# A change to a kernel

A Trainium2 kernel in Tile. Each change is traced through the code before it is run; then its result is given, and at the end why.

## The inputs

From the reference program:

~~~python
D_MODEL = 1024
BATCH = 1
SEQ = 256
DEPTH = 2
HEAD_DIM = 64
A_HEADS = 8
A_KV = 2
B_HEADS = 8
B_KV = 2
C_HEADS = 16
D_FF = 2816
GRID_W = 64
Q_BLOCK = 128
WINDOW = 128
NA_KH = 8
NA_KW = 16
ROPE_THETA = 10000.0
EPS = 1e-6
EVEN_IN = (A_HEADS + 2 * A_KV + B_HEADS + 2 * B_KV) * HEAD_DIM
EVEN_OUT = (A_HEADS + B_HEADS) * HEAD_DIM
ODD_IN = 3 * C_HEADS * HEAD_DIM
ODD_OUT = C_HEADS * HEAD_DIM
NEG_INF = -1e30
kernel_name = "hybrid_axial_window_neighbourhood_encoder"
_drawn_inputs = setup_inputs
def setup_inputs(seed: int = 0) -> dict:
    key = jax.random.key(seed)
    ks = iter(jax.random.split(key, 32))
    f32 = jnp.float32
    n_even = (DEPTH + 1) // 2
    n_odd = DEPTH // 2
    def w(shape, fan_in):
        return jax.random.normal(next(ks), shape, f32) * (fan_in ** -0.5)
    def gain(shape):
        return 1.0 + 0.1 * jax.random.normal(next(ks), shape, f32)
    return {
        "x": jax.random.normal(next(ks), (BATCH, SEQ, D_MODEL), f32),
        "ffn1_norm": gain((DEPTH, D_MODEL)),
        "ffn1_w_gate": w((DEPTH, D_MODEL, D_FF), D_MODEL),
        "ffn1_w_up": w((DEPTH, D_MODEL, D_FF), D_MODEL),
        "ffn1_w_down": w((DEPTH, D_FF, D_MODEL), D_FF),
        "mix_norm": gain((DEPTH, D_MODEL)),
        "ffn2_norm": gain((DEPTH, D_MODEL)),
        "ffn2_w_gate": w((DEPTH, D_MODEL, D_FF), D_MODEL),
        "ffn2_w_up": w((DEPTH, D_MODEL, D_FF), D_MODEL),
        "ffn2_w_down": w((DEPTH, D_FF, D_MODEL), D_FF),
        "even_w_in": w((n_even, D_MODEL, EVEN_IN), D_MODEL),
        "a_q_norm": gain((n_even, HEAD_DIM)),
        "a_k_norm": gain((n_even, HEAD_DIM)),
        "b_sink": 0.5 * jax.random.normal(next(ks), (n_even, B_HEADS), f32),
        "even_w_out": w((n_even, EVEN_OUT, D_MODEL), EVEN_OUT),
        "odd_w_qkv": w((n_odd, D_MODEL, ODD_IN), D_MODEL),
        "c_rel_bias": 0.1 * jax.random.normal(next(ks), (n_odd, C_HEADS, 2 * NA_KH - 1, 2 * NA_KW - 1), f32),
        "odd_w_out": w((n_odd, ODD_OUT, D_MODEL), ODD_OUT),
        "final_norm": gain((D_MODEL,)),
    }
def setup_inputs(seed=0):
    import zlib
    import numpy as np
    out = dict(_drawn_inputs(seed))
    spreads = {}
    factors = {'a_q_norm': 7.02, 'a_k_norm': 7.752, 'b_sink': 42.889, 'c_rel_bias': 3.317}
    for name, (base, spread) in spreads.items():
        noise = np.random.default_rng([zlib.crc32(name.encode()), seed]).standard_normal(out[name].shape)
        drawn = base * np.exp(spread * noise) if base else spread * noise
        out[name] = __import__('jax').numpy.asarray(drawn.astype(out[name].dtype))
    for name, factor in factors.items():
        out[name] = (out[name] * factor).astype(out[name].dtype)
    return out
~~~

## The kernel

This version passes the check below. Parts that the changes do not touch are left out, as marked.

~~~python
from contextlib import ExitStack
from functools import partial
import numpy as np
import concourse.bass as bass
import concourse.tile as tile
from concourse import mybir
F32 = mybir.dt.float32
F32R = mybir.dt.float32r
BF16 = mybir.dt.bfloat16
U16 = mybir.dt.uint16
AF = mybir.ActivationFunctionType
ALU = mybir.AluOpType
AX = mybir.AxisListType
PSUM = bass.MemoryType.PSUM
P = 128
T = 256
NT = 2
D = 1024
KD = D // P
FF = 2816
HD = 64
GRID_W = 64
ROWS = T // GRID_W
EPS = 1e-6
THETA = 10000.0
NEG = -1e30
SCALE = HD ** -0.5
FF_CHUNKS = [512, 512, 512, 512, 512]
FF_MIXED = 256
DOWN = {
    0: "p0 p1 p2 s3 p4 s5 p6 s7 p8 p10 p9",
    2: "p0 p2 p1 p3 s5 p4 s7 s8 p10 p6 p9",
    3: "p0 p2 s5 s3 p4 s8 p10 p6 p1 p9 p7",
    5: "p3 p0 s2 s5 p4 s1 p9 s7 s8 p6 p10",
}
SILUS = {0: 3, 2: 3, 3: 3, 5: 3}
FIT = {"wp": 7, "sum": 3}
RAWS = 3
RATE = {0: 0.6, 2: 0.68, 3: 0.51, 5: 0.68}
DOWN_RATE = {0: 1.24, 2: 1.38, 3: 1.32, 5: 1.2}
ENDS = {0: [0.43, 0], 2: [0.4, 1], 3: [0.34, 3], 5: [0.26, 2]}
EVEN_RATE = [0.38, 0.48, 0.48, 0.48, 0.5]
ODD_RATE = [0.51, 0.41, 0.51, 0.49, 0.51, 0.39, 0.49, 0.51]
HELD = 2
X_WAIT = 5
R_WAIT = 3
GLU_WAIT = 6
TURN_WAIT = [1, 16]
SUMS_AHEAD = {0: 3, 2: 3, 3: 3, 5: 4}
QUARTERS = {0: 3, 2: 3, 3: 3, 5: 4}
PLACES = {0: 2, 2: 2, 3: 2, 5: 3}
SUMS_WAIT = [8, 2]
SILU_WAIT = [3, 4, 2]
NAT_WAIT = 2
ROPE_WAIT = [3, 3]
KB_WAIT = {
    "a": [8, 7],
    "b": [8, 9],
}
KA_WAITS = [[1, 6], [0, 5]]
QA_WAIT = [9, 9]
ROWS, ROWS_WAIT = 4, 30
BIAS_WAIT, BIAS_GAP = 4, [0, 3]
EVEN_GAP = {
    "a": [2, 2, 2, 2, 2, 2, 2, 2],
    "b": [2, 2, 2, 3, 2, 2, 3, 2],
}
ODD_GAP = [[7, 4, 4, 4, 4, 4, 4, 4], [3, 3, 5, 3, 3, 3, 5, 4]]
EVEN_WAITS = {
    "a": [[2, 3, 4, 0], [0, 3, 3, 1, 1, 1], [2, 3, 4, 0], [0, 3, 3, 1, 1, 0], [2, 3, 2, 0], [0, 3, 3, 1, 0, 0], [3, 4, 3, 0], [1, 3, 3, 1, 3, 0]],
    "b": [[1, 3, 3, 0], [0, 3, 4, 0, 0, 1], [1, 3, 2, 1], [0, 3, 0, 0, 3, 2], [2, 3, 2, 2], [0, 3, 2, 0, 0, 1], [0, 3, 2, 0], [0, 2, 2, 0, 0, 1]],
}
ODD_WAITS = [
    [[2, 4, 5, 4], [4, 5, 5, 3, 1, 2], [2, 4, 5, 4], [2, 5, 5, 3, 3, 2], [2, 4, 5, 4], [2, 6, 3, 3, 1, 2], [2, 4, 7, 4], [2, 4, 6, 3, 0, 2]],
    [[0, 2, 4, 4], [4, 3, 3, 5, 0, 3], [0, 4, 4, 4], [4, 3, 3, 6, 0, 2], [0, 4, 4, 6], [4, 2, 3, 5, 0, 2], [0, 4, 4, 4], [4, 2, 1, 5, 0, 0]],
]
SEVEN = {
    0: {2: 3},
    2: {1: 2, 3: 2},
    3: {1: 2, 3: 2},
    5: {2: 3},
}
AHEAD_RATE = {
    0: 0.81,
    2: 0.62,
    3: 0.55,
    5: 0.6,
}
SEVEN_RATE = {
    0: 1.0,
    2: 1.09,
    3: 1.2,
    5: 1.08,
}
SEVEN_WAIT = {
    0: 22,
    2: 4,
    3: 5,
    5: 6,
}
SEVEN_GAP = {
    0: 2,
    2: 4,
    3: 2,
    5: 3,
}
WARM = 6
FILL = [1, 2]
SQ_WAIT = [4, 8]
AHEAD_START = 8
FIRST = [1, 1, 2, 2, 2]
FILLER = 96
HALF = [slice(0, HD), slice(HD, P)]
ROW = 224
BANKS = {"pj": 2, "s": 3, "o": 1, "tp": 2}
ORDERED = {
    mybir.EngineType.PE, mybir.EngineType.Activation, mybir.EngineType.DVE, mybir.EngineType.SP, mybir.EngineType.Pool
}
class Split:
    def __init__(self, raw, uses, last=False, narrow=False, kind="wp", then=None):
        self.raw, self.last, self.narrow, self.kind, self.then = raw, last, narrow, kind, then
        n = raw.shape[1]
        self.left = sum(uses[i % len(uses)] for i in range(n))
        self.parts, self.made = None, 0
    def step(self):
        return 1 if self.narrow else self.raw.shape[1]
class Piece:
    def __init__(self, split, i):
        self.split, self.i, self.w = split, i, split.raw.shape[-1]
def constants():
    f = np.float32
    def angles(pos, dim):
        inv = f(THETA) ** (-np.arange(0, dim, 2, dtype=f) / f(dim))
        a = pos.astype(f)[:, None] * inv[None, :]
        return np.cos(a), np.sin(a)
    pos = np.arange(T)
    c1, s1 = angles(pos, HD)
    cr, sr = angles(pos // GRID_W, HD // 2)
    cc, sc = angles(pos % GRID_W, HD // 2)
    ax_c = np.concatenate([cr, cr, cc, cc], 1)
    ax_s = np.concatenate([-sr, sr, -sc, sc], 1)
    ro_c = np.concatenate([c1, c1], 1)
    ro_s = np.concatenate([-s1, s1], 1)
    tab = np.stack([ax_c, ax_s, ro_c, ro_s, ro_c * f(SCALE), ro_s * f(SCALE)], 1)
    tab = tab.reshape(NT, P, 6, HD).transpose(1, 0, 2, 3).reshape(P, NT * 6 * HD)
    ident = np.eye(P, dtype=f)
    q = np.arange(P)[:, None]
    k = np.arange(P)[None, :]
    far0 = np.where(k <= q, f(0), f(NEG))
    far1 = np.where(k >= q, f(0), f(NEG))
    col = np.arange(GRID_W)
    start = np.clip(col - 8, 0, GRID_W - 16)
    inside = (col[None, :] >= start[:, None]) & (col[None, :] < start[:, None] + 16)
    near = np.where(inside, f(0), f(NEG))
    near = np.concatenate([near, near], 0)[:, ::-1]
    mats = np.concatenate([ident, near], 1)
    far = np.concatenate([far0, far1], 1)
    return {
        "c_tab": np.ascontiguousarray(tab.astype(f)),
        "c_mats": np.ascontiguousarray(mats.astype(f)),
        "c_far": np.ascontiguousarray(far.astype(f)),
    }
def pairs(stage):
    return [({"p": "plain", "s": "strassen"}[o[0]], int(o[1:])) for o in DOWN[stage].split()]
class Stage:
    def __init__(self, n):
        self.n, self.hT, self.r = n, [[], []], [None, None]
class Trunk:
    def __init__(self, ctx, tc, a, out):
        self.ctx, self.tc, self.nc, self.a, self.out = ctx, tc, tc.nc, a, out
        pool = lambda name, bufs, **kw: ctx.enter_context(tc.tile_pool(name=name, bufs=bufs, **kw))
        self.one = pool("one", 1)
        self.ph = None
        self.raw = pool("raw", RAWS)
        self.wp = pool("wp", FIT["wp"])
        self.two = pool("two", 2)
        self.acc = pool("acc", 1, space=PSUM)
        self.n = 0
        self.rate = RATE[0]
        self.tasks, self.last, self.last_v = [], [], [[], []]
        self.units, self.whole, self.queue, self.due, self.half = self.plan(), [], [], 0, None
        self.live = {kind: 0 for kind in FIT}
        self.ahead = len(FIRST) - RAWS
        self.hts = {}
    def name(self, s):
        self.n += 1
        return f"{s}_{self.n}"
    def bank(self, tag):
        return self.acc.tile([P, 512], F32, tag=tag, name=self.name(tag), bufs=BANKS[tag])
    def t(self, shape, tag, bufs=1, dtype=F32):
        return self.ph.tile(shape, dtype, tag=tag, name=self.name(tag), bufs=bufs)
    def little(self, shape, tag, bufs=1):
        return self.two.tile(shape, F32, tag=tag, name=self.name(tag), bufs=bufs)
    def phase(self, body, *args):
        with self.tc.tile_pool(name=self.name("phase"), bufs=1, reuse_waits="tile") as self.ph:
            body(*args)
    def spawn(self, gen, wait=0):
        task = [wait, gen]
        self.tasks.append(task)
        return task
    def start(self, gen):
        task = self.spawn(gen)
        self.step(task)
        return task
    def step(self, task):
        try:
            task[0] = next(task[1])
        except StopIteration:
            self.tasks.remove(task)
            task[1] = None
    def finish(self, task):
        while task[1] is not None:
            self.tick(False)
    def tick(self, supply=True):
        self.low()
        for task in list(self.tasks):
            task[0] -= 1
            if task[0] <= 0 and task[1] is not None:
                self.step(task)
        if supply:
            self.due += self.rate
            n = self.whole[0].step() if self.whole else 1
            if self.due >= n and self.room():
                self.due = min(self.due - n, n)
                self.supply()
    def room(self):
        if not self.whole:
            return False
        split = self.whole[0]
        return split.made > 0 or self.live[split.kind] < FIT[split.kind]
    def plan(self):
        a = self.a
        def columns(w2d, spans, units=None, kind="narrow"):
            w = sum(n for _, n in spans)
            k = 0
            for nk in units or (4, 4):
                pieces, o = [], 0
                for c0, n in spans:
                    src = w2d[k * P : (k + nk) * P, c0 : c0 + n].rearrange("(k p) n -> p k n", p=P)
                    pieces.append(((slice(0, P), slice(0, nk), slice(o, o + n)), src))
                    o += n
                yield pieces, nk, w, [2], kind
                k += nk
        def ffn(n, l, stage):
            c0 = 0
            for ci, w in enumerate(FF_CHUNKS):
                first = stage == 0 and c0 == 0
                if ci in SEVEN[stage]:
                    for k in range(0, KD, 2):
                        pieces = []
                        for i, name in enumerate(("_w_gate", "_w_up")):
                            src = a[n + name][l][k * P : (k + 2) * P, c0 : c0 + w].rearrange("(k p) n -> p k n", p=P)
                            pieces.append(((slice(0, P), slice(0, 2), slice(i * w, i * w + w)), src))
                        yield pieces, 2, D, [2], "strassen" if k >= KD - 2 * SEVEN[stage][ci] else "wide"
                    c0 += w
                    continue
# ... lines 257 to 265 left out
            for i, (kind, pair) in enumerate(pairs(stage)):
                src = a[n + "_w_down"][l][2 * pair * P : 2 * (pair + 1) * P, :].rearrange("(k p) n -> p k n", p=P)
                uses = [2, 3 if stage == 5 and i >= len(pairs(stage)) - HELD else 2]
                yield [(slice(0, P), src)], 2, D, uses, "wide" if kind == "plain" else kind
        def even():
            w_in, w_out = a["even_w_in"][0], a["even_w_out"][0]
            for spans in ([(512, 256), (1280, 256)], [(768, 512)], [(0, 512)]):
                yield from columns(w_in, spans)
            for g in (1, 0):
                for nh in range(2):
                    pieces = []
                    for s in range(2):
                        r0 = g * 512 + s * 256
                        src = w_out[r0 : r0 + 256, nh * 512 : nh * 512 + 512].rearrange("(j p) n -> p j n", p=HD)
                        pieces.append((slice(64 * s, 64 * s + 64), src))
                    yield pieces, 4, 512, [2], "narrow"
        def odd():
            w_qkv, w_out = a["odd_w_qkv"][0], a["odd_w_out"][0]
            for g in range(2):
                for i in (1, 0, 2):
                    yield from columns(w_qkv, [(i * D + g * 512, 512)])
            for g in range(2):
                for nh in range(2):
                    src = w_out[g * 512 : g * 512 + 512, nh * 512 : nh * 512 + 512].rearrange("(j p) n -> p j n", p=P)
                    yield [(slice(0, P), src)], 4, 512, [2], "narrow"
# ... lines 291 to 296 left out
    def load(self):
# ... lines 298 to 301 left out
        if nk * w > 512:
            raw = self.raw.tile([P, nk, w], F32, tag="raw", name=self.name("raw"))
# ... lines 304 to 307 left out
        halves = lambda t: t.rearrange("p (a w) -> p a w", a=2)
        if kind == "strassen":
            self.coming(self.strassen(raw, halves))
        else:
            views = [halves(raw[:, k, :]) for k in range(nk)] if w == D else [raw[:, k : min(k + 2, nk), :] for k in range(0, nk, 2)]
            self.coming([Split(view, uses, view is views[-1], kind == "narrow") for view in views])
    def coming(self, splits):
        self.whole += splits
        self.queue += [Piece(split, i) for split in splits for i in range(split.raw.shape[1])]
    def strassen(self, raw, halves):
        add = lambda o, x, y: self.nc.vector.tensor_tensor(o, x, y, op=ALU.add)
        first, second = halves(raw[:, 0, :]), halves(raw[:, 1, :])
        b21, b22, b11, b12 = (t[:, i, :] for t in (first, second) for i in range(2))
        flat = raw.rearrange("p k n -> p (k n)")
        def two_sums():
            two = splits[2].raw = self.t([P, 2, 512], "two")
            add(two, second[:, 1:2, :].to_broadcast([P, 2, 512]), halves(flat[:, 512:1536]))
        def other_sums():
            add(b12, splits[2].raw[:, 1, :], b22)
            add(b11, b12, b21)
# ... lines 328 to 334 left out
    def supply(self):
# ... lines 336 to 340 left out
        if split.parts is None:
            if split.kind == "wp":
                split.parts = [self.wp.tile([P, 2, 512], F32R, tag=n, name=self.name(n)) for n in ("hi", "lo")]
# ... lines 344 to 353 left out
    def low(self):
# ... lines 355 to 360 left out
        if split.then is not None:
            split.then()
            split.then = None
        if split.last and sl.stop == split.raw.shape[1]:
            if self.ahead:
                self.ahead -= 1
            else:
                self.load()
    def take(self, n):
        while len(self.queue) < n:
            self.load()
        got, self.queue = self.queue[:n], self.queue[n:]
        return got
    def mm(self, ps, lh, piece, first, last, sl=slice(None), on=False):
        split = piece.split
        while split.made <= piece.i:
            self.supply()
        if self.half is not None and self.half[0] is split and self.half[1].stop > piece.i:
            self.low()
        (h, l), (wh, wl) = lh, (t[:, piece.i, sl] for t in split.parts)
# ... lines 381 to 387 left out
    def high_part(self, hi, src):
        self.nc.scalar.activation(hi, src, AF.Copy)
    def low_part(self, lo, src, hi):
        self.nc.vector.tensor_tensor(lo, src, hi.bitcast(F32), op=ALU.subtract)
    def rstd(self, ss, n, width):
        nc = self.nc
        v = self.two.tile([P, 8], F32, tag="var", name=self.name("var"))
        nc.vector.tensor_scalar(v[:, :n], ss, 1.0 / width, EPS, op0=ALU.mult, op1=ALU.add)
        r = self.two.tile([P, 8], F32, tag=f"rstd{n}", name=self.name("rstd"), bufs=4)
        nc.gpsimd.tensor_tensor(r[:, :n], v[:, :n], self.mhalf[:, :n], op=ALU.pow)
        return r
    def row_rstd(self, tt, dest):
        nc = self.nc
        ss = self.two.tile([P, 2], F32, tag="ss", name=self.name("ss"))
        for i in range(2):
            sq = self.one.tile([P, 512], F32, tag="sq", name=self.name("sq"))
            nc.scalar.activation(sq, self.x[tt][:, i * 512 : i * 512 + 512], AF.Square, accum_out=ss[:, i : i + 1])
            yield 1
        s = self.two.tile([P, 1], F32, tag="s1", name=self.name("s1"))
        nc.vector.tensor_tensor(s, ss[:, 0:1], ss[:, 1:2], op=ALU.add)
        dest[tt] = self.rstd(s, 1, D)[:, 0:1]
    def part_h(self, tb, tt, i, k, j):
        if (i, tt) not in self.hts:
            self.hts[i, tt] = [self.one.tile([P, KD, P], F32R, tag=f"hT{tt}{p}", name=self.name(f"t{p}")) for p in "hl"]
        hi, lo = (t[:, k, :] for t in self.hts[i, tt])
        gain = self.gains[:, i * KD + k : i * KD + k + 1]
        self.nc.scalar.activation(hi, tb[:, j * P : j * P + P], AF.Copy, scale=gain)
        return hi, lo
    def part_l(self, tb, tt, i, k, j, hl):
        gain = self.gains[:, i * KD + k : i * KD + k + 1]
        self.nc.vector.scalar_tensor_tensor(
            hl[1], tb[:, j * P : j * P + P], gain, hl[0].bitcast(F32), op0=ALU.mult, op1=ALU.subtract
        )
    def prepare(self, tt, i, half, dest):
        nc = self.nc
        tb = self.bank("tp")
        for j in range(4):
            b = half * 4 + j
            nc.tensor.transpose(tb[:, j * P : (j + 1) * P], self.x[tt][:, b * P : (b + 1) * P], self.ident)
        yield 1
        his = [self.part_h(tb, tt, i, half * 4 + j, j) for j in range(4)]
        yield 1
        for j, hl in enumerate(his):
            self.part_l(tb, tt, i, half * 4 + j, j, hl)
        dest += his
    def ready(self, tt):
        while len(self.now.hT[tt]) < KD:
            self.tick(False)
        return self.now.hT[tt]
    def rstd_of(self, tt):
        while self.now.r[tt] is None:
            self.tick(False)
        return self.now.r[tt]
    def turned(self, src, n=4):
        tb = self.bank("tp")
        for i in range(n):
            self.nc.tensor.transpose(tb[:, i * P : (i + 1) * P], src[:, i * P : (i + 1) * P], self.ident)
        return tb
    def turned_over(self, m, w):
        two = self.t([P, 512], "turned", 3)
        planes, back = (t.bitcast(U16)[:, : 2 * w] for t in (two, m))
        self.nc.scalar.copy(planes.rearrange("p (h c) -> p h c", h=2), back.rearrange("p (c h) -> p h c", h=2))
        yield TURN_WAIT[0]
        self.nc.sync.dma_start_transpose(back.rearrange("p (j t) -> p j t", t=P), planes)
        yield TURN_WAIT[1]
        self.nc.scalar.copy(planes.rearrange("p (c h) -> p h c", h=2), back.rearrange("p (h c) -> p h c", h=2))
        yield 1
        return two
    def split_psum(self, tb, n, tag, dest):
        hi = self.t([P, n, P], f"{tag}h", 1, F32R)
        lo = self.t([P, n, P], f"{tag}l", 1, F32R)
        flat = lambda t: t.rearrange("p a b -> p (a b)")
        self.high_part(flat(hi), tb[:, : n * P])
        yield 1
        self.low_part(flat(lo), tb[:, : n * P], flat(hi))
        dest += [(hi[:, i, :], lo[:, i, :]) for i in range(n)]
    def stack_q(self, tb, tag, bufs, dest):
        X = [self.t([P, 4 * P], f"{tag}{s}", bufs, F32R) for s in range(2)]
        for s in range(2):
            self.high_part(X[s][HALF[s]], tb[HALF[s]])
        yield 1
        for s in range(2):
            self.low_part(X[s][HALF[1 - s]], tb[HALF[s]], X[s][HALF[s]])
        dest += [[X[s][:, b * P : b * P + P] for s in range(2)] for b in range(4)]
    def stack_k(self, tb, Z, X):
        for s in range(2):
            self.high_part(Z[s][HALF[s]], tb[HALF[s]])
        yield 1
        for s in range(2):
            self.nc.gpsimd.tensor_copy(X[s][HALF[1 - s]], Z[s][HALF[s]].bitcast(F32))
            self.low_part(X[s][HALF[s]], tb[HALF[s]], Z[s][HALF[s]])
    def keys_tiles(self, shape, name, bufs=1):
        Z, X = ([self.t(shape, f"{name}{kind}{s}", bufs, F32R) for s in range(2)] for kind in "zx")
        for s in range(2):
            self.nc.gpsimd.memset(Z[s][HALF[1 - s]].bitcast(F32), 0.0)
        return Z, X
    def project(self, hT, pieces, tag):
        ps = self.bank(tag)
        n = len(pieces)
        for k in range(n):
            self.mm(ps[:, : pieces[k].w], hT[k], pieces[k], k == 0, k == n - 1)
        return ps
    def add_to_x(self, tt, sl, ps, scale, last=True):
        nxt = self.next
        if nxt.n < 6:
            yield 1
        x = self.x[tt][:, sl.start : sl.start + ps.shape[-1]]
        self.nc.vector.scalar_tensor_tensor(x, ps, scale, x, op0=ALU.mult, op1=ALU.add)
        if last:
            self.after(tt, sl, nxt)
    def first_gates(self, W):
        nc, now = self.nc, self.now
        ps = [self.bank("s") for _ in range(NT)]
        turned = []
        def turn(j):
            banks = [self.bank("pj" if j % 2 else "tp") for _ in range(NT)]
            for tt in range(NT):
                if j + tt == 1 and j == 0:
                    self.warm(FILL[0])
                for i in range(2):
                    k = 2 * j + i
                    nc.tensor.transpose(banks[tt][:, i * P : i * P + P], self.x[tt][:, k * P : k * P + P], self.ident)
            return banks
        def parts(j, banks):
            for tt in range(NT):
                now.hT[tt] += [self.part_h(banks[tt], tt, 0, 2 * j + i, i) for i in range(2)]
            for i in range(2):
                self.supply()
                for tt in range(NT):
                    self.part_l(banks[tt], tt, 0, 2 * j + i, i, now.hT[tt][2 * j + i])
                self.low()
        parts(0, turn(0))
        self.warm(FILL[1])
        self.due = -AHEAD_START * RATE[0]
        for tt in range(NT):
            self.spawn(self.row_rstd(tt, now.r), SQ_WAIT[tt])
        for j in range(KD // 2):
            if j + 1 < KD // 2:
                banks = turn(j + 1)
                parts(j + 1, banks)
            for k in (2 * j, 2 * j + 1):
                for tt in range(NT):
                    self.mm(ps[tt], now.hT[tt][k], W[k], k == 0, k == KD - 1)
        return ps
    def ffn(self):
        nc = self.nc
        self.rate = RATE[self.now.n]
        gT = [{}, {}]
        down = pairs(self.now.n)
        tasks = []
        paired = {2 * pair: [] for kind, pair in down if kind == "strassen"}
        sums, whole = {}, set()
        def silu(tt, w, g, s):
            yield 1
            nc.scalar.activation(s[:, :w], g[:, :w], AF.Silu, scale=self.rstd_of(tt))
        def glu(tt, f0, w, u, s):
            yield 1
            m = self.t([P, 512], "glu", 3)
            nc.vector.scalar_tensor_tensor(m[:, :w], u[:, :w], self.now.r[tt], s[:, :w], op0=ALU.mult, op1=ALU.mult)
            self.spawn(transposed(tt, f0, w, m), GLU_WAIT)
        def transposed(tt, f0, w, m):
            n = w // P
            tb = yield from self.turned_over(m, w)
            pairs = [f for f in range(f0, f0 + n) if f in paired and f + 1 < f0 + n]
            parts = []
            for f in pairs:
                yield from quarters(tt, f, tb, f - f0)
            if tt == 1 and f0 + n - 2 in pairs:
                n -= 1
            yield from self.split_psum(tb, n, f"g{tt}_{f0}_", parts)
            for j, part in enumerate(parts):
                gT[tt][f0 + j] = part
            if tt == 1:
                whole.update(pairs)
        def quarters(tt, f, tb, at):
            block = lambda i: tb[:, (at + i) * P : (at + i + 1) * P]
            if tt == 0:
                paired[f] = self.t([P, 4, P], "quarters", QUARTERS[self.now.n])
                nc.scalar.activation(paired[f][:, 0:2, :].rearrange("p a b -> p (a b)"), tb[:, at * P : (at + 2) * P], AF.Copy)
                return
            q = paired[f][:, 2:4, :].rearrange("p a b -> p (a b)")
            nc.scalar.activation(q, tb[:, at * P : (at + 2) * P], AF.Copy)
            yield 1
        def sums_of(f):
            while f not in whole:
                yield 1
            k = paired[f]
            d = k[:, 3:4, :].to_broadcast([P, 2, P])
            nc.vector.tensor_tensor(k[:, 2:4, :], d, k[:, 2:0:-1, :], op=ALU.subtract)
            nc.vector.tensor_tensor(k[:, 1, :], k[:, 2, :], k[:, 1, :], op=ALU.subtract)
            nc.vector.tensor_tensor(k[:, 0, :], k[:, 1, :], k[:, 0, :], op=ALU.add)
            yield SUMS_WAIT[0]
            hi, lo = (self.t([P, 4, P], f"k{p}", PLACES[self.now.n], F32R) for p in "hl")
            self.high_part(hi, k)
            yield SUMS_WAIT[1]
            self.low_part(lo, k, hi)
            sums[f] = [(hi[:, i, :], lo[:, i, :]) for i in (3, 2, 1, 0)]
        K = []
        sevens = SEVEN[self.now.n]
        most = max(sevens.values())
        def x_sums():
            yield SEVEN_WAIT[self.now.n]
            gap = SEVEN_GAP[self.now.n]
            X = []
            for tt in range(NT):
                while len(self.now.hT[tt]) < KD:
                    yield 1
                x = self.t([P, 2, 512], ("shi", "slo")[tt], FIT["sum"], F32R).bitcast(F32)
                X.append(x.rearrange("p a (k t) -> p (a k) t", t=P)[:, : 2 * most, :])
                hi, lo = (t.bitcast(F32)[:, KD - 2 * most :, :] for t in self.hts[self.now.n, tt])
                nc.vector.tensor_tensor(X[tt], hi, lo, op=ALU.add)
                yield gap
            k0, k1, k2, k3 = (X[tt][:, i::2, :] for tt in range(NT) for i in range(2))
            for o, x, y, op in [
                (k2, k3, k2, ALU.subtract), (k3, k3, k1, ALU.subtract), (k1, k2, k1, ALU.subtract), (k0, k1, k0, ALU.add)
            ]:
                nc.vector.tensor_tensor(o, x, y, op=op)
                yield gap
            places = [(f"g0_{sum(FF_CHUNKS[:ci]) // P}_", FF_CHUNKS[ci] // P) for ci in range(max(sevens), len(FF_CHUNKS))]
            places = [(tag, n, 1) for tag, n in places[:2]] + [("k", 4, PLACES[self.now.n])] * 2
            for (tag, n, bufs), k in zip(places, (k0, k1, k2, k3)):
                hi, lo = (self.t([P, n, P], tag + p, bufs, F32R)[:, :most, :] for p in "hl")
                self.high_part(hi, k)
                yield gap
                self.low_part(lo, k, hi)
                K.append([(hi[:, q, :], lo[:, q, :]) for q in range(most)])
        def seven_gates(f0, w, pairs7):
            while len(K) < 4:
                self.tick(False)
            self.rate = SEVEN_RATE[self.now.n]
            h, M, c = self.now.hT, {}, {}
            op = nc.vector.tensor_tensor
            def copy():
                c["m"] = self.t([P, 512], "glu", 3)
                nc.scalar.activation(c["m"], M["1"], AF.Copy)
                yield 1
            def common():
                yield 1
                while "m" not in c:
                    yield 1
                w = self.t([P, 512], "silu", SILUS[self.now.n])
                op(w, M["6"], c["m"], op=ALU.add)
                yield 1
                y = self.t([P, 512], "glu", 3)
                op(y, M["5"], w, op=ALU.subtract)
                yield 1
                nc.vector.scalar_tensor_tensor(w, M["7"], -1.0, w, op0=ALU.mult, op1=ALU.add)
                c["y"], c["w"] = y, w
            def first_gate():
                yield 1
                while "m" not in c:
                    yield 1
                s = self.t([P, 512], "silu", SILUS[self.now.n])
                op(s, M["00"], c["m"], op=ALU.add)
                yield SILU_WAIT[0]
                nc.scalar.activation(s, s, AF.Silu, scale=self.now.r[0])
                c["s"] = s
            def up(tt, o, u, s):
                nc.vector.scalar_tensor_tensor(o, u, self.now.r[tt], s, op0=ALU.mult, op1=ALU.mult)
                self.spawn(transposed(tt, f0, w, o), GLU_WAIT)
                yield 1
            def rest():
                yield 1
                while "s" not in c or "w" not in c:
                    yield 1
                y, z, m = c["y"], c["w"], c["m"]
                op(y, M["01"], y, op=ALU.add)
                yield 1
                tasks.append(self.start(up(0, y, y, c["s"])))
                yield 1
                op(m, M["10"], z, op=ALU.add)
                yield 1
                op(z, M["5"], z, op=ALU.subtract)
                yield 1
                if "11" in M:
                    op(z, M["11"], z, op=ALU.add)
                yield SILU_WAIT[1]
                nc.scalar.activation(m, m, AF.Silu, scale=self.now.r[1])
                yield SILU_WAIT[2]
                tasks.append(self.start(up(1, m, z, m)))
            def product(name, lh, piece, first, last):
                self.mm(M[name], lh, piece, first, last)
            n7 = KD // 2 - pairs7
            M.update((name, self.bank(tag)) for name, tag in [("00", "s"), ("01", "s"), ("10", "s")])
            if n7:
                M["11"] = self.bank("o")
            for q in range(KD // 2):
                k, first, last = 2 * q, q == n7, q == KD // 2 - 1
                if q < n7:
                    pieces = self.take(4)
                    for i in range(2):
                        for n, piece in enumerate(pieces[2 * i : 2 * i + 2]):
                            for tt in range(NT):
                                product(f"{tt}{n}", h[tt][k + i], piece, k + i == 0, tt == n == 1 and i == 1 and q + 1 == n7)
                    continue
                b11, b21, b22, t7, t5, t8, t6 = self.take(7)
                if first:
                    for task in tasks:
                        self.finish(task)
                    M.update((name, self.bank(tag)) for name, tag in [("1", "pj"), ("5", "pj"), ("7", "tp")])
                    M["6"] = self.bank("tp" if n7 else "o")
                j = q - (KD // 2 - most)
                product("1", h[0][k + 1], b11, first, last)
                if last:
                    self.start(copy())
                product("00", h[0][k], b21, q == 0, last)
                if last:
                    tasks.append(self.start(first_gate()))
                product("01", K[0][j], b22, q == 0, last)
                product("7", K[3][j], t7, first, last)
                product("5", K[2][j], t5, first, last)
                product("10", h[1][k], t8, q == 0, last)
                product("6", K[1][j], t6, first, last)
            self.start(common())
            tasks.append(self.start(rest()))
        f0 = 0
        self.spawn(x_sums())
        for ci, w in enumerate(FF_CHUNKS):
            if ci in sevens:
                seven_gates(f0, w, sevens[ci])
                f0 += w // P
                continue
            self.rate = (AHEAD_RATE if ci + 1 in sevens else RATE)[self.now.n]
            tags = ["pj", "s", "s", "pj"] if ci - 1 in sevens else ["s", "s", "pj", "pj"]
            G = self.take(KD)
            S = []
            if self.now.n + ci == 0:
                both = self.first_gates(G)
            for tt in range(NT):
                g = both[tt] if self.now.n + ci == 0 else self.project(self.ready(tt), G, tags[tt])
                S.append(self.t([P, 512], "silu", SILUS[self.now.n]))
                self.start(silu(tt, w, g, S[tt]))
            U = self.take(KD)
            for tt in range(NT):
                u = self.project(self.now.hT[tt], U, tags[NT + tt])
                tasks.append(self.start(glu(tt, f0, w, u, S[tt])))
            f0 += w // P
        def ask(i):
            if i < len(down) and down[i][0] == "strassen":
                self.spawn(sums_of(2 * down[i][1]))
        w, V = FF_MIXED, self.take(KD)
        for i in range(SUMS_AHEAD[self.now.n]):
            ask(i)
        for tt in range(NT):
            both = self.project(self.now.hT[tt], V, "s")
            s = self.t([P, 512], "silu", SILUS[self.now.n])
            self.start(silu(tt, w, both, s))
            tasks.append(self.start(glu(tt, f0, w, both[:, w:], s)))
        W = {}
        parts = [[slice(0, 512), slice(512, 1024)] for _ in range(NT)]
        if self.next.n == 6:
            self.last_gain = self.t([P, D], "last_gain")
            self.nc.sync.dma_start(self.last_gain, self.a["final_norm"].partition_broadcast(P))
            parts[1] = [slice(0, 512), slice(512, 896), slice(896, 1024)]
        Y = [[self.bank(("o", "pj")[i] if tt == 0 else "s") for i in range(2)] for tt in range(NT)]
        begun = set()
        def use(f, tt, sl, last=False, to=None):
            while f not in gT[tt]:
                self.tick(False)
            i = sl.start // 512
            at = slice(sl.start % 512, (sl.stop - 1) % 512 + 1)
            if to is not None:
                self.mm(to, gT[tt][f], W[f][i], f == held[0], last, at)
                return
            self.mm(Y[tt][i][:, at], gT[tt][f], W[f][i], (tt, i) not in begun, last, at)
            begun.add((tt, i))
        M = {}
        def seven(pair, first, last):
            b11, b21, b22, t7, t5, t8, t6 = self.take(7)
            if first:
                for task in tasks:
                    self.finish(task)
                self.rate = DOWN_RATE[self.now.n]
            f = 2 * pair
            while f not in sums:
                self.tick(False)
            def temp(name, tag, lh, piece):
                if first:
                    M[name] = self.bank(tag)
                self.mm(M[name], lh, piece, first, last)
            d3, d1, d2, d4 = sums[f]
            temp("1", "pj", gT[0][f + 1], b11)
            if last:
                M["c"] = self.t([P, 512], "silu", SILUS[self.now.n])
                nc.scalar.activation(M["c"], M["1"], AF.Copy, scale=0.5)
            self.mm(Y[0][0], gT[0][f], b21, False, False)
            self.mm(Y[0][1], d4, b22, False, False)
            temp("7", "tp", d3, t7)
            temp("5", "s", d1, t5)
            self.mm(Y[1][0], gT[1][f], t8, False, False)
            temp("6", "tp", d2, t6)
        def combine():
            op = nc.vector.scalar_tensor_tensor
            x = lambda tt, i: self.x[tt][:, i * 512 : i * 512 + 512]
            more = lambda o, y: nc.vector.tensor_tensor(o, o, y, op=ALU.add)
            c = M["c"]
            op(x(0, 0), M["1"], 0.5, x(0, 0), op0=ALU.mult, op1=ALU.add)
            yield 1
            v = self.t([P, 512], "silu", SILUS[self.now.n])
            op(v, M["6"], 0.5, c, op0=ALU.mult, op1=ALU.add)
            yield 1
            w = self.t([P, 512], "glu", 3)
            op(w, M["7"], -0.5, v, op0=ALU.mult, op1=ALU.add)
            yield 1
            y = self.t([P, 512], "silu", SILUS[self.now.n])
            op(y, M["5"], 0.5, v, op0=ALU.mult, op1=ALU.subtract)
            yield 1
            more(x(0, 1), y)
            z = self.t([P, 512], "glu", 3)
            yield 1
            op(z, M["5"], 0.5, w, op0=ALU.mult, op1=ALU.subtract)
            yield 1
            more(x(1, 0), w)
            yield 1
            more(x(1, 1), z)
        order = [i for i, (kind, _) in enumerate(down) if kind == "strassen"]
        for i, (kind, pair) in enumerate(down[:-HELD]):
            ask(i + SUMS_AHEAD[self.now.n])
            if kind == "strassen":
                seven(pair, i == order[0], i == order[-1])
                if i == order[-1]:
                    self.start(combine())
                    self.rate, self.due = ENDS[self.now.n]
                continue
            for f in (2 * pair, 2 * pair + 1):
                W[f] = self.take(2)
                for tt in range(NT):
                    for half in range(2):
                        use(f, tt, slice(half * 512, half * 512 + 512))
        if self.next.n == 6:
            last = [self.t([P, 2, 512], "shi", FIT["sum"], F32R) for _ in range(NT)]
            self.last = [t.bitcast(F32).rearrange("p a w -> p (a w)") for t in last]
        held = [f for _, pair in down[-HELD:] for f in (2 * pair, 2 * pair + 1)]
        for f in held:
            W[f] = self.take(2)
        for tt in range(NT):
            for sl in parts[tt]:
                to = self.bank("tp")[:, : sl.stop - sl.start] if sl.start > 512 else None
                for f in held:
                    use(f, tt, sl, f == held[-1], to)
                self.start(self.add_to_x(tt, sl, Y[tt][sl.start // 512] if to is None else to, 0.5))
    def attend(self, qT, has_q, kT, v, has_v, tag, dest, gap, waits, norm, sink=None, bias=None, scale=None):
        nc = self.nc
        pT, sums, exs = {}, {}, {}
        def pair(tt, b0, s):
            wait = iter(waits[tt * 4 + b0 + s])
            if s == 0:
                sums[tt, b0] = self.little([P, 2, 2], "sums", 4)
                exs[tt, b0] = None if sink is None else self.little([P, 2, 2], "es", 4)
            e = exs[tt, b0]
            S = self.scores(tt, b0, s, qT(tt), kT, sink is not None)
            yield next(wait)
            src, m, by = self.maxima(S, tt, b0, s, sink, bias, scale)
            if e is not None:
                nc.gpsimd.tensor_tensor(e[:, s, :], sink[:, s * 4 + b0 : s * 4 + b0 + 2], m, op=ALU.add)
            yield next(wait)
            p = self.exps(src, m, by, sums[tt, b0][:, s, :])
            if e is not None:
                nc.scalar.activation(e[:, s, :], e[:, s, :], AF.Exp)
            self.normalise(p, sums[tt, b0][:, s, :], None if e is None else e[:, s, :], norm)
            yield next(wait)
            tb = self.transposed(p)
            yield next(wait)
            pT[tt, b0, s] = self.t([P, 2, 2, P], "pt", 4)
            flat = pT[tt, b0, s].rearrange("p a b c -> p (a b c)")
            nc.scalar.activation(flat, tb, AF.Copy)
            if s == 0:
                return
            yield next(wait)
            O = self.bank("o")[:, : 2 * P]
            while not has_v():
                yield 1
            self.weigh(O, b0, v, pT[tt, b0, 0], pT[tt, b0, 1])
            yield next(wait)
            yield from self.split_psum(O, 2, f"{tag}{tt}{b0}", dest[tt])
        for tt in range(NT):
            for b0 in (0, 2):
                for s in range(2):
# ... lines 866 to 868 left out
                    yield gap[tt * 4 + b0 + s]
        while len(dest[NT - 1]) < 4:
            yield 1
    def weigh(self, O, b0, v, *pT):
        for i in range(2):
            for kc in range(2):
                for s in range(2):
                    self.nc.tensor.matmul(
                        O[64 * s : 64 * s + 64, i * P : i * P + P],
                        v(b0 + i, s, kc),
                        pT[s][:, i, kc, :],
                        start=(kc == 0),
                        stop=(kc == 1),
                    )
    def scores(self, tt, b0, s, qT, kT, masked):
        nc = self.nc
        S = self.bank("s").rearrange("p (h k) -> p h k", h=2)
        for i in range(2):
            q, (kz, kx) = qT[b0 + i][s], kT(b0 + i)
            nc.tensor.matmul(S[:, i, :], q, kz[s], start=True, stop=False)
            nc.tensor.matmul(S[:, i, :], q, kx[s], start=False, stop=not masked)
            if masked:
                far = 1 - tt
                nc.tensor.matmul(S[:, i, far * P : far * P + P], self.ident16, self.far[tt], start=False, stop=True)
        return S
# ... lines 894 to 896 left out
        src, by = S, [1.0, 1.0]
# ... lines 898 to 919 left out
    def exps(self, src, m, by, sums):
        nc = self.nc
        p = self.t([P, 2, T], "p", 4) if src.space == PSUM else src
        for i in range(2):
            nc.scalar.activation(
                p[:, i, :], src[:, i, :], AF.Exp, bias=m[:, i : i + 1], scale=by[i], accum_out=sums[:, i : i + 1]
            )
        return p
    def normalise(self, p, sums, e, eng):
        nc = self.nc
        if e is not None:
            tot = self.little([P, 2], "tot", 6)
            nc.vector.tensor_tensor(tot, sums, e, op=ALU.add)
            sums = tot
        r = self.little([P, 2], "r", 6)
        nc.vector.reciprocal(r, sums)
        for i in range(2):
            eng.tensor_scalar(p[:, i, :], p[:, i, :], r[:, i : i + 1], 1.0, op0=ALU.mult, op1=ALU.mult)
    def transposed(self, p):
        nc = self.nc
        tb = self.bank("tp")
        for i in range(2):
            for kc in range(2):
                o = (i * 2 + kc) * P
                nc.tensor.transpose(tb[:, o : o + P], p[:, i, kc * P : kc * P + P], self.ident)
        return tb
# ... lines 946 to 949 left out
        def times(o, i, t):
            if r is None:
                eng.tensor_tensor(o, i, t, op=ALU.mult)
            else:
                eng.scalar_tensor_tensor(o, i, r, t, op0=ALU.mult, op1=ALU.mult)
# ... lines 955 to 967 left out
    def squares(self, x, n, r):
        sq = self.t([P, n, HD], f"sq{n}", 2)
        flat = lambda t: t.rearrange("p a b -> p (a b)")
        self.nc.scalar.activation(flat(sq), flat(x), AF.Square, scale=r)
        return sq
    def head_rstd(self, sq, n):
        ss = self.little([P, n], f"ssq{n}", 2)
        self.nc.vector.tensor_reduce(ss, sq, axis=AX.X, op=ALU.add)
        return self.rstd(ss, n, HD)[:, :n]
    def even(self, sink):
# ... lines 978 to 989 left out
        by = [None, None]
# ... lines 991 to 1030 left out
        def heads(g):
            return self.attend(
                lambda tt: qT[g][tt],
                lambda tt, b0: len(made[g]) > 2 + tt and all(task[1] is None for task in made[g][: 3 + tt]),
                lambda b: kT[g],
                lambda b, s, kc: vv[g][kc][:, s * HD : s * HD + HD],
# ... lines 1037 to 1045 left out
        def both():
            yield from heads("b")
            yield from heads("a")
        self.rate = next(rates)
        W = self.take(KD)
# ... lines 1051 to 1055 left out
        for g in "ba":
            self.rate = next(rates)
            W = self.take(KD)
# ... lines 1059 to 1064 left out
    def out_proj(self, oT, attention, rates):
        for g in range(2):
            self.rate = next(rates)
            W = self.take(8)
            for tt in range(NT):
                ps = [self.bank("pj") for _ in range(2)]
                for half in range(2):
                    while len(oT[g][tt]) < 2 * half + 2:
                        self.tick(False)
                    for nh in range(2):
# ... lines 1075 to 1080 left out
    def fetch_row(self, rel, n):
        row = self.row_pool.tile([P, 2, ROW], F32, tag="rows", name=self.name("rows"), bufs=ROWS)
        for j in range(2):
            off = 2 * n * 465 + (5 - j) * 31 - 48
            src = bass.AP(rel.tensor, rel.offset + off, [[1, 64], [465, 2], [1, 5 * 31 + 64]])
            self.nc.sync.dma_start(row[64 * j : 64 * j + 64, :, 0 : 5 * 31 + 64], src)
        self.rows.append(row)
    def first_rows(self, rel):
        for n in range(ROWS):
            yield ROWS_WAIT
            self.fetch_row(rel, n)
    def bias_tables(self, rel, tables, read):
        nc = self.nc
        yield BIAS_WAIT
        for n in range(8):
            while n >= 5 and read[n - 5] < 4 or n == 4 and read[1] < 2:
                yield 1
            bias = self.t([P, 2, 6, GRID_W], "bias", 5)
# ... lines 1099 to 1109 left out
    def odd(self, rel):
# ... lines 1111 to 1116 left out
        def bias(g, tt, b, s):
            read[4 * g + b] += 1
            return tables[4 * g + b][:, s, 2 - 2 * tt : 6 - 2 * tt, ::-1]
# ... lines 1120 to 1136 left out
        def values(tt, ps, vv):
            yield 1
            v = self.t([P, 512], f"ov{tt}", 2)
            nc.scalar.activation(v, ps, AF.Copy, scale=self.now.r[tt])
            vv.append(v)
        def heads(g, qT, kT, vv):
            return self.attend(
                lambda tt: qT[tt],
                lambda tt, b0: (
                    len(made[g]) > 2 + tt
                    and all(task[1] is None for task in made[g][: 3 + tt])
                    and len(tables) > 4 * g + b0 + 1
                ),
                lambda b: [[t[:, b, :] for t in tiles] for tiles in kT],
                lambda b, s, kc: vv[kc][:, (2 * b + s) * HD : (2 * b + s + 1) * HD],
                lambda: len(vv) == NT,
                f"ot{g}_",
                oT[g],
# ... lines 1155 to 1159 left out
        def both():
            yield from groups[0]
            while len(groups) == 1:
                yield 1
            yield from groups[1]
        for g in range(2):
# ... lines 1166 to 1168 left out
            for i in (1, 0, 2):
                self.rate = next(rates)
                W = self.take(KD)
# ... lines 1172 to 1183 left out
    def after(self, tt, sl, nxt):
        nc = self.nc
        if nxt.n < 6:
            half = sl.start // 512
            self.spawn(self.prepare(tt, nxt.n, half, nxt.hT[tt]), X_WAIT)
            if half == 1:
                self.spawn(self.row_rstd(tt, nxt.r), R_WAIT)
            return
        h, w = sl.start // 512, sl.stop - sl.start
# ... lines 1193 to 1195 left out
        v = self.two.tile([P, 1], F32, tag="last_v", name=self.name("v"), bufs=6)
        if (tt, h) in ((0, 1), (1, 0)):
            nc.scalar.activation(sq, x[:, sl], AF.Square, scale=D ** -0.5, accum_out=v)
        else:
            so_far = self.last_v[1][-1] if tt else EPS
            if tt and sl.start == 512:
                nc.vector.tensor_scalar(so_far, so_far, EPS, None, op0=ALU.add)
            nc.vector.tensor_tensor_reduce(sq[:, :w], x[:, sl], x[:, sl], 1.0 / D, so_far, ALU.mult, ALU.add, v)
# ... lines 1204 to 1216 left out
    def last_r(self, v):
        r = self.two.tile([P, 1], F32, tag="last_r", name=self.name("r"))
        self.nc.gpsimd.tensor_tensor(r, v, self.mhalf[:, 0:1], op=ALU.pow)
        return r
    def rows_out(self, tt, r, scaled):
        y = self.last[tt]
        self.nc.scalar.activation(y[:, scaled], y[:, scaled], AF.Copy, scale=r)
        out = self.out.rearrange("b s d -> (b s) d")[tt * P : tt * P + P, :]
        for queue, part in ((self.nc.sync, slice(512, D)), (self.nc.scalar, slice(0, 512))):
            queue.dma_start(out[:, part], y[:, part])
    def next_stage(self):
        self.now, self.next = self.next, Stage(self.next.n + 1)
    def tables(self):
        nc = self.nc
        yield 30
        self.tab = self.even_pool.tile([P, NT, 6, HD], F32, tag="tab", name="tab")
        nc.sync.dma_start(self.tab, self.a["c_tab"].rearrange("p (t i d) -> p t i d", t=NT, i=6))
        m16 = self.even_pool.tile([P, 4 * P], BF16, tag="m16", name="m16")
        nc.gpsimd.tensor_copy(m16[:, 0:P], self.ident)
        far = self.even_pool.tile([P, 2 * P], F32, tag="far", name="far")
# ... lines 1237 to 1242 left out
        gq = self.even_pool.tile([P, 2, HD], F32, tag="gq", name="gq")
        nc.sync.dma_start(gq[:, 0, :], self.a["a_q_norm"][0].partition_broadcast(P))
        nc.sync.dma_start(gq[:, 1, :], self.a["a_k_norm"][0].partition_broadcast(P))
        self.gtab = self.even_pool.tile([P, NT, 4, HD], F32, tag="gtab", name="gtab")
# ... lines 1247 to 1258 left out
    def run(self):
        nc, a, one = self.nc, self.a, self.one
        zeros = one.tile([P, 512], F32, tag="sq", name="zeros")
# ... lines 1262 to 1264 left out
        def warm(n):
            for _ in range(n):
                nc.tensor.matmul(nothing, zero16[:, :P], zero16, start=True, stop=True)
# ... lines 1268 to 1271 left out
        mats = self.mats = one.tile([P, 2 * P], F32, tag="mats", name="mats")
# ... lines 1273 to 1275 left out
        self.x = [one.tile([P, D], F32, tag=f"x{tt}", name=f"x{tt}") for tt in range(NT)]
        xin = a["x"].rearrange("b s d -> (b s) d")
        def load_x(queue, c0, c1):
            for tt in range(NT):
                queue.dma_start(self.x[tt][:, c0:c1], xin[tt * P : tt * P + P, c0:c1])
        self.next = Stage(0)
        def first():
# ... lines 1283 to 1285 left out
            nc.scalar.activation(warm, zeros[:, 0:1], AF.Silu)
            for n in range(len(FIRST)):
                if n == 1:
                    load_x(nc.sync, 256, 512)
# ... lines 1290 to 1295 left out
        with self.tc.tile_pool(name="tables", bufs=1, reuse_waits="tile") as self.even_pool:
# ... lines 1297 to 1302 left out
        with self.tc.tile_pool(name="rows", bufs=1, reuse_waits="tile") as self.row_pool:
# ... lines 1304 to 1310 left out
_INS = [
# ... lines 1312 to 1315 left out
def kernel(**inputs):
# ... lines 1317 to 1325 left out
    for n, v in {**given, **fixed}.items():
        arrays[f"in_{n}"] = v
        args[n] = nc.dram_tensor(f"in_{n}", v.shape, mybir.dt.from_np(v.dtype), kind="ExternalInput").ap()
    out = nc.dram_tensor("out_0", (1, T, D), F32, kind="ExternalOutput").ap()
# ... lines 1330 to 1335 left out
~~~

## The check

Each version is built for the chip and then run in the instruction-level simulator with its race detector on. The run must end, and the outputs must be finite and agree with the reference within bounds. A version can fail by a data race, a semaphore race, a deadlock, NaN or inf, wrong values, a read of memory that it has not written, or a refusal by the build. The simulator fills memory that was never written with NaN and refuses most reads of bytes that still belong to an earlier tile. Tile gives a tile its slot at its first write; tiles of one tag take their slots in the order in which the code first writes them, while other ready work may be reordered; a deadlock over slots is found when the kernel is built. The race detector takes semaphore waits and drains, with what follows from them, as order. Queue order serves between TensorE's matmuls and transposes, except in the row-tile case below; on another engine it does not order a compute instruction's write after an earlier compute instruction's read, whatever the distance. It also counts as data races, when nothing orders them, two engines on one PSUM bank and 32-partition quadrant, reads included; two matmuls from different row tiles of one tiling mode into one bank and quadrant; and two Pool instructions in which different Q7 cores both read or both write the same 16 partitions, the cores being counted from each operand's start partition. A wait on an engine's compute instruction covers its earlier compute instructions. Most reads of SBUF or PSUM bytes last written under another tensor's name are refused, padding included.

## Change 1, to the kernel above

~~~diff
--- before.py
+++ after.py
@@ -28,7 +28,7 @@
 FF_CHUNKS = [512, 512, 512, 512, 512]
 FF_MIXED = 256
 DOWN = {
-    0: "p0 p1 p2 s3 p4 s5 p6 s7 p8 p10 p9",
+    0: "p0 p2 s1 p4 s3 p6 s5 p8 s7 p10 p9",
     2: "p0 p2 p1 p3 s5 p4 s7 s8 p10 p6 p9",
     3: "p0 p2 s5 s3 p4 s8 p10 p6 p1 p9 p7",
     5: "p3 p0 s2 s5 p4 s1 p9 s7 s8 p6 p10",
~~~

### Trace

1. The diff has one hunk: `DOWN[0]` goes from `p0 p1 p2 s3 p4 s5 p6 s7 p8 p10 p9` to `p0 p2 s1 p4 s3 p6 s5 p8 s7 p10 p9`. Through `pairs(0)` it touches the weight plan, `paired`, the tags `quarters`, `kh`/`kl` and `g1_0_*`, and the stage 0 calls of `ask` and `seven`. No other constant moves: `QUARTERS[0]` is 3, `PLACES[0]` 2, `SUMS_AHEAD[0]` 3.

2. Is every pair still covered? The new list holds 0, 2, 1, 4, 3, 6, 5, 8, 7, 10, 9, which is all eleven (2816 / 256). The plan and `ffn` both iterate `pairs(stage)`, so loads and takes stay in step. The last two are plain, as `HELD` = 2 requires. Strassen pairs go from three (3, 5, 7) to four (1, 3, 5, 7).

3. Are the accumulators begun before the first `seven`? `seven` passes `first=False` on `Y[0][0]`, `Y[0][1]` and `Y[1][0]`. `p0` comes first and `use` starts all four (tt, half) banks with `(tt, i) not in begun`. This is sound.

4. Does pair 1 lose a block that it needs? For chunk 0 with tt = 1, `f0 + n - 2` = 2 is in `pairs`, so n becomes 3 and `gT[1][3]` is not made. `seven(1)` reads `gT[0][3]`, `gT[0][2]`, `gT[1][2]` and `sums[2]`, never `gT[1][3]`. The smaller `g1_0_` tile is not borrowed either: `x_sums` borrows `g0_8_` and `g0_12_`. Nothing fails here.

5. `paired` now has keys 2, 6, 10, 14. The tile is made by `paired[f] = self.t([P, 4, P], "quarters", QUARTERS[self.now.n])`, and its first write is the ScalarE `activation` into `[:, 0:2, :]` when tt = 0. Chunks are four blocks wide, so the first writes come in the order f = 2 (chunk 0), 6 (chunk 1), 10 (chunk 2, the seven-product chunk), 14 (chunk 3). That is four tiles on three slots. The old list made only 6, 10 and 14.

6. Who frees a slot? A quarters tile is last read in `sums_of`: three DVE steps, then `self.high_part(hi, k)` on ScalarE and `self.low_part(lo, k, hi)` on DVE. Generators of `sums_of` come only from `ask`, and the first calls, `for i in range(SUMS_AHEAD[...])`, follow `w, V = FF_MIXED, self.take(KD)`, after the whole loop over `FF_CHUNKS`. With 3 ahead, the entries asked are p0, p2 and s1, so `sums_of(2)` is the first.

7. Could the fourth first write be issued after that? `glu` for chunk 3, tt = 0 is started after its U projection. It waits 1, then `GLU_WAIT` 6, then in `turned_over` 1, 16 and 1: about 25 ticks before `quarters(0, 14, ...)`. Still to come before `ask` are 8 matmul steps for tt = 1 and 32 for chunk 4, so 40. The tail of `mm` (lines 381 to 387) is left out; a tick for each `mm` is assumed, as the wait constants imply. On that reading f = 14 is written about 15 steps into chunk 4, well before any `sums_of`.

8. Does stage 5 of the passing code contradict this, with five Strassen pairs on four slots? Its order of first writes is 2, 4, 10, 14, 16. The fifth belongs to chunk 4, whose 25 ticks span 8 steps of tt = 1 and 16 of the mixed chunk, ending about when the down loop begins. `ask` has by then spawned `sums_of(4)`, which needs about 1 + 8 + 2 ticks, so the slot of f = 4 is released first. Stages 2 and 3 have three pairs on three slots. The counts agree.

9. In stage 0 no such release precedes f = 14. The slots of 2, 6 and 10 are all pinned by reads emitted later, and the ScalarE write of f = 14 stands ahead of the `high_part` of `sums_of(2)` on the same engine. The Trainium skill's PSUM page calls the ScalarE queue strict FIFO, and `ORDERED` names Activation, though its use is left out. The write waits for a release whose reader waits behind the write.

10. Other places: `kh`/`kl` with two places follow consumption, since s3, s5 and s7 are asked two entries before use at loop indices 1, 3 and 5. `combine` still starts at the last Strassen pair. Neither adds an earlier fault. The cycle over the `quarters` slots is met first, when the build assigns slots, on any schedule that keeps ScalarE order. The forecast is a deadlock; the residual doubt is the hidden tick rate and ordering code.

Verdict before the run: it deadlocks (chance of passing: 6 in 100).

### Result

The version deadlocked.

~~~text
DeadlockException: Deadlock detected!
Tile quarters_232_1075 (needed by I-1076, InstActivation from kernel.py::566) is waiting for a slot of tag 'quarters' of pool 'phase_3' (bufs=3); all of that tag's slots are held by quarters_105_525, quarters_151_717, quarters_204_954.
Tile raw_243_1128 (needed by I-1129, InstDMACopy from kernel.py::307) is waiting for a slot of tag 'raw' of pool 'raw' (bufs=3); all of that tag's slots are held by raw_211_977, raw_224_1042, raw_229_1064.
If the tiles on a line above must be live at the same time, raise bufs= for their tag or give some of them another tag.
  line 1330, in kernel: with tile.TileContext(nc, schedule_with_timeline_sim=True) as tc, ExitStack() as ctx:
~~~

## Trying a fix

Steps 5 to 9 found this: quarters_232_1075 is f = 14, its writer I-1076; quarters_105_525, quarters_151_717 and quarters_204_954 are f = 2, 6 and 10. The raw line likely follows from it. With `ask` where it stands, `DOWN[0]` makes four tiles live together, so `QUARTERS[0]` is raised to 4.

~~~diff
--- before.py
+++ after.py
@@ -48,5 +48,5 @@
 TURN_WAIT = [1, 16]
 SUMS_AHEAD = {0: 3, 2: 3, 3: 3, 5: 4}
-QUARTERS = {0: 3, 2: 3, 3: 3, 5: 4}
+QUARTERS = {0: 4, 2: 3, 3: 3, 5: 4}
 PLACES = {0: 2, 2: 2, 3: 2, 5: 3}
 SUMS_WAIT = [8, 2]
~~~

Four Strassen pairs then have four slots, so no first write waits. The slot costs 2 KiB per partition. The smaller `g1_0_` pair returns 1 KiB, and stage 5 already carries four slots plus a third `k` place and `last_gain`, although stage 0 likely shares space with the tables pool. Two `k` places are enough, since each ask follows the use two pairs back. The main doubts are the space total and the left-out supply order. Chance of passing: 86 in 100.

The patched version was refused by the build.

~~~text
ValueError: Not enough space for pool "phase_3" with 106 kb per partition, max_allocated=0 in MemoryType.SB. There was 105.84375 kb per partition left
  Pool allocated at kernel.py:195
  line 1330, in kernel: with tile.TileContext(nc, schedule_with_timeline_sim=True) as tc, ExitStack() as ctx:
~~~

### A second try, on top of the first

The first cause stands, and the deadlock no longer shows; its patch fell short on space, a cost of the added slot. `phase_3` needs 106 kb per partition and 105.84375 are left, so 0.15625 kb, or 160 bytes, are missing. The fourth `quarters` slot added [P, 4, P] of F32, 2 kb. The tables pool is likely open around this phase, since `tables` fills it as a task. It holds `gq`, [P, 2, HD] of F32, 512 bytes, a local that likely serves only to build `gtab`. The `sq` slot in `self.one` has 2 kb and lies idle between the squares of `row_rstd` early in stage 0 and those after its last pairs. Placing `gq` there frees 512 bytes and takes no buffer from the pipelines. Shrinking `glu` or `silu` would cost buffers that are in use.

~~~diff
--- before.py
+++ after.py
@@ -1241,5 +1241,5 @@
         self.sink = self.little([P, 8], "sink")
         nc.sync.dma_start(self.sink, self.a["b_sink"][0].partition_broadcast(P))
-        gq = self.even_pool.tile([P, 2, HD], F32, tag="gq", name="gq")
+        gq = self.one.tile([P, 2, HD], F32, tag="sq", name="gq")
         nc.sync.dma_start(gq[:, 0, :], self.a["a_q_norm"][0].partition_broadcast(P))
         nc.sync.dma_start(gq[:, 1, :], self.a["a_k_norm"][0].partition_broadcast(P))
~~~

With 512 bytes freed, 106.34375 kb should be left for 106. `row_rstd` writes its squares within about ten ticks, `tables` yields 30 before it goes on, and the next squares come at the end of stage 0, so the single `sq` slot passes in order. The risks are a left-out late use of `gq`, a tables pool that is not open here, and a later fault that the refusal hid. Chance of passing: 83 in 100.

The patched version passed the check.

The run confirms that four `quarters` slots suffice and that moving `gq` frees enough space. It measured no tick counts. The `QUARTERS` hunk alone was refused for space, the `gq` hunk was not tried alone, and the patched version was not run on a chip. The patch cures the fault. It gives up 2 KiB for the slot, and the `gq` loads now wait for `sq`. The open tables pool and the idle `sq` were guesses at left-out lines. No printed place needs the same mend.

## Why change 1 failed

A first write needs a free slot of its tag, and a release that must itself come after that write cannot supply it. Here every release needs a `high_part` on ScalarE, emitted behind the waiting ScalarE write, as the printed place of `ask`, after the `FF_CHUNKS` loop, shows. How `ORDERED` is applied is not printed. Before the change, stage 0 had three pairs on three slots.

The space rule is separate: a pool must fit in what the pools open around it leave, so where nothing is spare, an added slot has to be paid for, for instance in that pool or in one open around it.

On a chip. The build stops while the instructions are being ordered, so no program exists and nothing reaches a chip.

The trace in hindsight. The trace's forecast was right, and by the real cause. Steps 5, 6, 7 and 9 decided it.

Step 7 is off in "about 15 steps into chunk 4": 25 - 8 gives about 17, which still precedes any `ask`. Step 10 is false in "asked two entries before use": s3, s5 and s7 sit at indices 4, 6 and 8 and are asked at 1, 3 and 5, three entries ahead.

The tick per `mm` in steps 7 and 8, and the use of `ORDERED` in step 9, rested on left-out lines. The trace did not weigh the space that a further slot takes, which the first try met.

To carry over. When a reordered list adds a tile to a tag with a fixed slot count, count, at each first write, that tile and the earlier ones whose releases cannot come before the write, for instance because a last reader stands behind it on an engine that keeps its order, and compare that count with `bufs`. Before raising `bufs`, add up the space that is left.
